# A change to a kernel

A Trainium2 kernel in Tile. Each change is traced through the code before it is run; then its result is given, and at the end why.

## The inputs

From the reference program:

~~~python
D_MODEL = 1024
BATCH = 1
SEQ = 256
DEPTH = 2
GRID_W = 64
CTX_LEN = 256
MIX_WIDTH = D_MODEL
FNET_WIDTH = MIX_WIDTH // 2
FNET_GROUPS = 4
FNET_GROUP_DIM = FNET_WIDTH // FNET_GROUPS
GLA_WIDTH = MIX_WIDTH - FNET_WIDTH
GLA_HEADS = 4
GLA_DV = GLA_WIDTH // GLA_HEADS
GLA_DK = GLA_DV // 2
GLA_QK = GLA_HEADS * GLA_DK
GATE_RANK = 16
GATE_NORMALIZER = 16.0
GLA_CHUNK = 64
D_FF = 2816
N_EXPERTS = 8
TOP_K = 2
EXPERT_FF = 3584
N_DENSE = (DEPTH + 1) // 2
N_MOE = DEPTH // 2
EPS = 1e-6
SPLIT_POINTS = (FNET_WIDTH,
                FNET_WIDTH + GLA_QK,
                FNET_WIDTH + 2 * GLA_QK,
                FNET_WIDTH + 2 * GLA_QK + GLA_WIDTH,
                FNET_WIDTH + 2 * GLA_QK + 2 * GLA_WIDTH,
                FNET_WIDTH + 2 * GLA_QK + 2 * GLA_WIDTH + GATE_RANK)
IN_WIDTH = FNET_WIDTH + 2 * GLA_QK + 2 * GLA_WIDTH + 2 * GATE_RANK
kernel_name = 'hybrid_fnet_gla_moe_dit'
_drawn_inputs = setup_inputs
def setup_inputs(seed: int = 0) -> dict:
    key = jax.random.key(seed)
    ks = jax.random.split(key, 26)
    nrm = lambda k, shape, s: jax.random.normal(k, shape, jnp.float32) * s
    D = D_MODEL
    return {
        'x': nrm(ks[0], (BATCH, SEQ, D), 1.0),
        'c': nrm(ks[1], (BATCH, D), 1.0),
        'ctx': nrm(ks[2], (BATCH, CTX_LEN, D), 1.0),
        'c_ctx': nrm(ks[3], (D,), 1.0),
        'w_mod': nrm(ks[4], (DEPTH, D, 6 * D), 0.5 * D ** -0.5),
        'b_mod': nrm(ks[5], (DEPTH, 6 * D), 0.02),
        'norm_mix_w': 1.0 + nrm(ks[6], (DEPTH, D), 0.02),
        'norm_ffn_w': 1.0 + nrm(ks[7], (DEPTH, D), 0.02),
        'w_in': nrm(ks[8], (DEPTH, D, IN_WIDTH), D ** -0.5),
        'w_gate_f': nrm(ks[9], (DEPTH, GATE_RANK, GLA_QK), GATE_RANK ** -0.5),
        'b_gate_f': nrm(ks[10], (DEPTH, GLA_QK), 0.5),
        'w_gate_b': nrm(ks[11], (DEPTH, GATE_RANK, GLA_QK), GATE_RANK ** -0.5),
        'b_gate_b': nrm(ks[12], (DEPTH, GLA_QK), 0.5),
        'gla_norm_w': 1.0 + nrm(ks[13], (DEPTH, GLA_DV), 0.02),
        'w_out': nrm(ks[14], (DEPTH, MIX_WIDTH, D), MIX_WIDTH ** -0.5),
        'ffn_w1': nrm(ks[15], (N_DENSE, D, D_FF), D ** -0.5),
        'ffn_w3': nrm(ks[16], (N_DENSE, D, D_FF), D ** -0.5),
        'ffn_w2': nrm(ks[17], (N_DENSE, D_FF, D), D_FF ** -0.5),
        'router_w': nrm(ks[18], (N_MOE, D, N_EXPERTS), D ** -0.5),
        'moe_w1': nrm(ks[19], (N_MOE, N_EXPERTS, D, EXPERT_FF), D ** -0.5),
        'moe_w3': nrm(ks[20], (N_MOE, N_EXPERTS, D, EXPERT_FF), D ** -0.5),
        'moe_w2': nrm(ks[21], (N_MOE, N_EXPERTS, EXPERT_FF, D), EXPERT_FF ** -0.5),
        'final_norm_w': 1.0 + nrm(ks[22], (D,), 0.02),
    }
def setup_inputs(seed=0):
    import zlib
    import numpy as np
    out = dict(_drawn_inputs(seed))
    spreads = {}
    factors = {'norm_mix_w': 4.62, 'norm_ffn_w': 3.311, 'gla_norm_w': 8.0, 'final_norm_w': 2.83}
    for name, (base, spread) in spreads.items():
        noise = np.random.default_rng([zlib.crc32(name.encode()), seed]).standard_normal(out[name].shape)
        drawn = base * np.exp(spread * noise) if base else spread * noise
        out[name] = __import__('jax').numpy.asarray(drawn.astype(out[name].dtype))
    for name, factor in factors.items():
        out[name] = (out[name] * factor).astype(out[name].dtype)
    return out
~~~

## The kernel

This version passes the check below. Parts that the changes do not touch are left out, as marked.

~~~python
import math
from contextlib import ExitStack
import numpy as np
import concourse.bass as bass
import concourse.tile as tile
from concourse import mybir
from concourse._compat import with_exitstack
F32 = mybir.dt.float32
F32R = mybir.dt.float32r
BF = mybir.dt.bfloat16
I32 = mybir.dt.int32
U32 = mybir.dt.uint32
AF = mybir.ActivationFunctionType
OP = mybir.AluOpType
PSUM = bass.MemoryType.PSUM
D = 1024
L = 256
KB = 8
# ... lines 19 to 25 left out
NRM, NHM, NLM = 4, 3, 3
U0, Q0, K0, V0, G0, L0 = 0, 512, 768, 1024, 1536, 2048
def host_consts():
    i = np.arange(128)
    ident = np.eye(128)
# ... lines 31 to 60 left out
def hybrid_kernel(ctx: ExitStack, tc: tile.TileContext, a: dict, out: bass.AP, dbg=None, upto="end"):
    nc = tc.nc
    dbg = dbg or {}
    def dump(name, src):
        if name in dbg:
            nc.sync.dma_start(dbg[name], src)
    consts = ctx.enter_context(tc.tile_pool(name="consts", bufs=1))
    modp = ctx.enter_context(tc.tile_pool(name="mods", bufs=1))
    wp = ExitStack()
# ... lines 70 to 88 stand in the diff
        return w2d[r0:r0 + nb * 128, c0:c0 + cols].rearrange("(k p) c -> p k c", p=128)
    def mm3(ps, lh, ll, rh, rl, start, stop):
# ... lines 91 to 98 stand in the diff
    dl_l = cA.tile([128, 2, 512], F32R, name="dl_l")
    dd_h = cA.tile([128, 2, 128], F32R, name="dd_h")
    dd_l = cA.tile([128, 2, 128], F32R, name="dd_l")
    sel = consts.tile([5, 2], F32, name="sel")
# ... lines 103 to 118 stand in the diff
    lfl = cA.tile([33, 512], F32, name="lfl")
    pre = tc.alloc_tile_pool(name="pre", bufs=1, side="right", reuse_waits="tile")
    ps_pre = tc.alloc_tile_pool(name="ps_pre", bufs=1, space=PSUM)
    rows = pre.tile([5, 2048], F32, name="rows")
    nc.scalar.dma_start(rows[4:5, :], a["b_mod"][0:1, 0:2048])
    xin = []
# ... lines 125 to 154 stand in the diff
                kb = 2 * k2 + j
                for t in range(2):
                    nc.tensor.transpose(ps[:, j, t * 128:(t + 1) * 128],
                                        xns[t][:, kb * 128:(kb + 1) * 128], ident)
            for j in range(2):
                kb = 2 * k2 + j
# ... lines 161 to 190 stand in the diff
        for j in range(4):
            b = ch * 4 + j
            nc.tensor.matmul(colps[:, b, :], rows[:, b * 128:(b + 1) * 128], sel, start=True, stop=True)
        if ch % 2:
            s = ch // 2
# ... lines 196 to 202 stand in the diff
    AX0 = acols(0, 0, modc[0], 0)
# ... lines 204 to 210 stand in the diff
    for l in range(2):
        nc.vector.memset(gw[l], 0.0)
# ... lines 213 to 216 left out
    nc.vector.memset(lfl, 1.0)
    ps_pre.release()
    pre.release()
    if upto == "h":
        blkp.release()
        wp.close()
        return
    gp = {}
    def mod_chunk(l, col, n_src, rows_out=None, cols_out=None):
        accs = []
        for x in range(n_src):
            acc = modp.tile([128, 512], F32, name="acc", tag=f"acc{x}", bufs=ACCB)
# ... lines 229 to 242 stand in the diff
                nc.tensor.matmul(ps, ones, accs[x], start=True, stop=True)
                nc.scalar.activation(rows_out[x], ps, AF.Copy)
            else:
                for j in range(4):
# ... lines 247 to 267 stand in the diff
                return False
        return True
    def mixer(l, hb, mx, psp, mods, cat):
        first = l == 0
        seqs = (0, 1) if first else (1,)
        coff = 0 if first else 256
        w = a["w_in"][l]
        ns = len(seqs)
        sb = seqs[0]
# ... lines 277 to 280 left out
        gs = mx.tile([128, ns, 4, 256], F32, name="gs")
        uh = mx.tile([128, 2 * ns, 512], F32R, name="uh")
# ... lines 283 to 315 stand in the diff
                nc.tensor.matmul(z, lfl[:, t * 128:(t + 1) * 128], gw[l], start=True, stop=True)
                tt = temp()
# ... lines 318 to 324 stand in the diff
                for dr in range(2):
                    for c in range(2):
                        o = (dr * 2 + c) * 128
                        nc.tensor.matmul(cps[:, o:o + 128], ls[:, dr * 256 + c * 128:dr * 256 + (c + 1) * 128],
                                         trif if dr == 0 else trib, start=True, stop=True)
                for dr in range(2):
                    nc.scalar.activation(bb[:, t // 2, dr, :, (t % 2) * 128:(t % 2 + 1) * 128],
                                         cps[:, dr * 256:(dr + 1) * 256].rearrange("p (c t) -> p c t", c=2), AF.Copy)
                if t % 2:
                    yield
# ... lines 335 to 341 left out
            def states():
                e = temp().rearrange("p (d c t) -> p d c t", d=2, c=2)
                for dr in range(2):
                    for t in range(2):
                        for c in range(2):
                            b = both if (dr == 0) == (t == 0) else None
                            bias = both[:, 0, dr, c:c + 1] if b is not None else tots[:, 0, dr, c, t:t + 1]
                            nc.scalar.activation(e[:, dr, c, t * 128:(t + 1) * 128],
                                                 bb[:, 0, dr, c, t * 128:(t + 1) * 128],
                                                 AF.Exp, scale=-1.0, bias=bias)
                for dr in range(2):
                    nc.vector.tensor_mul(e[:, dr], e[:, dr], k[:, 0])
                yield
                kt = temp().rearrange("p (d c t x) -> p d c t x", d=2, c=2, t=2)
                for dr in range(2):
                    tp = small2(None)
                    for c in range(2):
                        for t in range(2):
                            o = (c * 2 + t) * 128
                            nc.tensor.transpose(tp[:, o:o + 128], e[:, dr, c, t * 128:(t + 1) * 128], ident)
                    nc.scalar.activation(kt[:, dr].rearrange("p c t x -> p (c t x)"), tp, AF.Copy)
                yield
                for dr in range(2):
                    kv = small2(None)
                    for c in range(2):
                        for t in range(2):
                            nc.tensor.matmul(kv[:, c * 256:(c + 1) * 256], kt[:, dr, c, t, :],
# ... lines 369 to 373 left out
                yield
            def sequence(s):
                ks = k[:, s].rearrange("p c t -> p (c t)")
                qs = q[:, s - sb].rearrange("p c t -> p (c t)")
# ... lines 378 to 428 left out
                for c in range(2):
                    nc.scalar.activation(e[:, 0, c, 0, :], bb[:, s, 0, c, 0:128], AF.Exp, scale=-1.0,
                                         bias=tots[:, s, 0, c, 0:1])
                    nc.scalar.activation(e[:, 0, c, 1, :], bb[:, s, 1, c, 128:256], AF.Exp, scale=-1.0,
                                         bias=tots[:, s, 1, c, 1:2])
# ... lines 434 to 445 left out
                if s == 1:
                    e = temp().rearrange("p (d c t x) -> p d c t x", d=2, c=2, t=2)
                    for dr in range(2):
                        t0 = dr
                        nc.scalar.activation(e[:, dr, :, t0, :], bb[:, 1, dr, :, t0 * 128:(t0 + 1) * 128], AF.Exp)
                        for c in range(2):
                            nc.scalar.activation(e[:, dr, c, 1 - t0, :],
                                                 bb[:, 1, dr, c, (1 - t0) * 128:(2 - t0) * 128], AF.Exp,
                                                 bias=tots[:, 1, dr, c, t0:t0 + 1])
                    ev = e.rearrange("p d c t x -> p d (c t x)")
                    for dr in range(2):
                        nc.vector.tensor_mul(ev[:, dr], ev[:, dr], qs)
# ... lines 458 to 463 stand in the diff
                    for c in range(2):
                        hd = 2 * c + r
# ... lines 466 to 483 left out
                    nc.scalar.activation(rs, ms, AF.Ln, bias=epsc)
                    nc.scalar.activation(rs, rs, AF.Exp, scale=-0.5)
# ... lines 486 to 489 left out
                    nc.vector.tensor_mul(rs, rs, of)
                    yield
# ... lines 492 to 498 stand in the diff
                        o0 = s * 256 - coff
                        hi, lo = cb[:, 0, o0:o0 + 256], cb[:, 1, o0:o0 + 256]
                        yj = y[:, j * 256:(j + 1) * 256]
                        nc.scalar.activation(hi, yj, AF.Copy)
                        nc.vector.tensor_tensor(lo, yj, hi.bitcast(F32), op=OP.subtract)
                    yield
            if first:
                yield from sequence(0)
            yield from states()
            yield from sequence(1)
        def fourier():
            for s in seqs:
                for g2 in range(2):
                    vh = mx.tile([128, 2, 512], F32R, name="vh", tag="vh", bufs=1)
                    vl = mx.tile([128, 2, 512], F32R, name="vl", tag="vl", bufs=1)
                    for j in range(2):
                        g = 2 * g2 + j
                        ps = psp.tile([128, 512], F32, name="mm", tag="mm", bufs=4)
# ... lines 517 to 521 left out
                        nc.vector.tensor_tensor(vl[:, j, :], ps, vh[:, j, :].bitcast(F32), op=OP.subtract)
                    ps = psp.tile([128, 512], F32, name="mm", tag="mm", bufs=4)
                    p2 = ps.rearrange("p (j t) -> p j t", j=2)
                    for r in range(2):
                        mm3(p2, dd_h[:, r, :], dd_l[:, r, :], vh[:, :, r * 256:(r + 1) * 256],
                            vl[:, :, r * 256:(r + 1) * 256], r == 0, r == 1)
                    for j in range(2):
                        cb = cat(2 * g2 + j)
                        o0 = s * 256 - coff
                        hi, lo = cb[:, 0, o0:o0 + 256], cb[:, 1, o0:o0 + 256]
                        nc.scalar.activation(hi, p2[:, j, :], AF.Copy)
                        nc.vector.tensor_tensor(lo, p2[:, j, :], hi.bitcast(F32), op=OP.subtract)
# ... lines 534 to 543 stand in the diff
            nc.scalar.activation(v[:, t, :], ps, AF.Copy)
        def sink_u(t, ps):
            t -= 2 * sb
            nc.scalar.activation(uh[:, t, :], ps, AF.Copy)
# ... lines 548 to 570 stand in the diff
            pull(G, 2)
            pull(mods, 1)
        while pull(G, 1):
            pull(mods, 1)
# ... lines 575 to 599 stand in the diff
        if kb not in cats:
            cats[kb] = blkp.tile([128, 2, 512], F32R, name="blk")
        return cats[kb]
    mx0 = tc.alloc_tile_pool(name="mx0", bufs=1, side="right", reuse_waits="tile")
    ps0 = tc.alloc_tile_pool(name="ps0", bufs=1, space=PSUM, reuse_waits="tile")
    def small(shape):
        return ps0.tile([128, 512], F32, name="sc", tag="sc", bufs=2)
    dlr = mx0.tile([128, 2, 512], F32, name="dlr", tag="e", bufs=3)
    nc.scalar.dma_start(dlr, a["k_dl"])
    nc.scalar.activation(dl_h, dlr, AF.Copy)
# ... lines 610 to 625 left out
        for kb in range(8):
# ... lines 627 to 633 left out
    rxp = tc.alloc_tile_pool(name="rx", bufs=1, side="right", reuse_waits="tile")
    hbp = tc.alloc_tile_pool(name="hb", bufs=8, side="right", reuse_waits="tile")
    rcp = tc.alloc_tile_pool(name="rc", bufs=1, side="right", reuse_waits="tile")
    ff = tc.alloc_tile_pool(name="ff", bufs=1, side="right", reuse_waits="tile")
    resid = {}
    for t in range(4):
        resid[t] = (rcp if t < 2 else rxp).tile([128, D], F32, name=f"resid{t}")
        src = a["ctx"] if t < 2 else a["x"]
        nc.scalar.dma_start(resid[t], src[0, (t % 2) * 128:(t % 2 + 1) * 128, :])
    def norm_pairs(l, which, mc, pool, psp, tag, bufs, blks, off=(0, 256)):
        cols = {0: acols(l, which, mc, 1) if off[0] is not None else None, 1: acols(l, which, mc, 0)}
        xns = {}
        def after(t):
            xns[t] = norm_tile(resid[t], pool)
# ... lines 648 to 659 stand in the diff
            nc.sync.dma_start(dbg["h2"][:, kb], h2[kb].bitcast(F32))
    if upto == "wout0":
        ff.release()
        rcp.release()
        hbp.release()
        rxp.release()
        blkp.release()
        wp.close()
# ... lines 668 to 730 stand in the diff
        for t in range(4):
            nc.sync.dma_start(dbg["r1"][:, t], resid[t])
    psF.release()
    ff.release()
    rcp.release()
    blkp.release()
    if upto == "ffn0":
        hbp.release()
        rxp.release()
        wp.close()
        return
    mx1 = tc.alloc_tile_pool(name="mx1", bufs=1, side="right", reuse_waits="tile")
    ps1 = tc.alloc_tile_pool(name="ps1", bufs=1, space=PSUM, reuse_waits="tile")
    def small(shape):
        return ps1.tile([128, 512], F32, name="sc", tag="sc", bufs=2)
    cats1 = {}
    def cat1(kb):
# ... lines 748 to 759 stand in the diff
    wp.close()
    if "r2" in dbg:
        for t in range(2):
            nc.sync.dma_start(dbg["r2"][:, t], resid[t + 2])
    if upto == "mix1":
# ... lines 765 to 771 stand in the diff
        return psM.tile([128, 512], F32, name="sc", tag="sc", bufs=2)
    rt = mo.tile([128, 320], F32, name="rt")
    nc.scalar.dma_start(rt, bass.AP(tensor=a["k_rt"].tensor, offset=a["k_rt"].offset, ap=[[0, 128], [1, 320]]))
    before = rt[:, 0:64].rearrange("p (e f) -> p e f", e=8)
    iota = rt[:, 64:320]
    rw = mo.tile([128, KB, NE], F32, name="rw")
    nc.scalar.dma_start(rw, a["router_w"][0].rearrange("(k p) e -> p k e", p=128))
    AXM = acols(1, 1, modc[1, 1], 0)
    xh = mo.tile([128, 2, D], F32R, name="xh")
    xl = mo.tile([128, 2, D], F32R, name="xl")
# ... lines 782 to 784 left out
    for k2 in range(4):
        ps = scps().rearrange("p (j t) -> p j t", j=2)
# ... lines 787 to 790 left out
        for j in range(2):
            kb = 2 * k2 + j
            nc.scalar.activation(h2r[:, kb, :], ps[:, j, :], AF.Identity, scale=AXM[0][:, kb:kb + 1],
                                 bias=AXM[1][:, kb:kb + 1])
    for t in range(2):
        for kb in range(KB):
# ... lines 797 to 815 left out
    pp = psM.tile([128, 3, 8], F32, name="pp", tag="y", bufs=2)
# ... lines 817 to 871 left out
                    h32 = mo.tile([128, 256], F32, name="h32", tag="h32", bufs=2)
# ... lines 873 to 916 left out
        for _ in gather(0):
# ... lines 918 to 936 left out
                sil = mo.tile([128, 512], F32, name="sil", tag="sil", bufs=2)
# ... lines 938 to 965 left out
        xn = norm_tile(acc[:, t, :], mo)
# ... lines 967 to 986 left out
~~~

## The check

Each version is built for the chip and then run in the instruction-level simulator with its race detector on. The run must end, and the outputs must be finite and agree with the reference within bounds. A version can fail by a data race, a semaphore race, a deadlock, NaN or inf, wrong values, a read of memory that it has not written, or a refusal by the build. The simulator fills memory that was never written with NaN and refuses most reads of bytes that still belong to an earlier tile. Tile gives a tile its slot at its first write; tiles of one tag take their slots in the order in which the code first writes them, while other ready work may be reordered; a deadlock over slots is found when the kernel is built. The race detector takes semaphore waits and drains, with what follows from them, as order. Queue order serves between TensorE's matmuls and transposes, except in the row-tile case below; on another engine it does not order a compute instruction's write after an earlier compute instruction's read, whatever the distance. It also counts as data races, when nothing orders them, two engines on one PSUM bank and 32-partition quadrant, reads included; two matmuls from different row tiles of one tiling mode into one bank and quadrant; and two Pool instructions in which different Q7 cores both read or both write the same 16 partitions, the cores being counted from each operand's start partition. A wait on an engine's compute instruction covers its earlier compute instructions. Most reads of SBUF or PSUM bytes last written under another tensor's name are refused, padding included.

## Change 1, to the kernel above

~~~diff
--- before.py
+++ after.py
@@ -70,19 +70,20 @@
     wpool = wp.enter_context(tc.tile_pool(name="weights", bufs=1, reuse_waits="tile"))
     cA = wp.enter_context(tc.tile_pool(name="constsA", bufs=1, reuse_waits="tile"))
     blkp = tc.alloc_tile_pool(name="blk", bufs=8, reuse_waits="tile")
-    W = {"pool": wpool, "raw": 3, "hi": 2, "lo": 2}
-    def load_unit(src, shape):
+    W = {"pool": wpool, "n": 1024, "raw": 4, "hi": 3, "lo": 3, "mraw": 3}
+    def load_unit(src, shape, ring="raw"):
         n = shape[0] * shape[1]
-        raw = W["pool"].tile([128, 2048], F32, name="raw", tag="raw", bufs=W["raw"])
+        raw = W["pool"].tile([128, W["n"]], F32, name=ring, tag=ring, bufs=W[ring])
         v = raw[:, :n].rearrange("p (a b) -> p a b", a=shape[0])
         nc.sync.dma_start(v, src)
         return raw, n, shape
     def split_unit(u):
         raw, n, shape = u
-        hi = W["pool"].tile([128, 2048], F32R, name="hi", tag="hi", bufs=W["hi"])
-        lo = W["pool"].tile([128, 2048], F32R, name="lo", tag="lo", bufs=W["lo"])
-        nc.scalar.activation(hi[:, :n], raw[:, :n], AF.Copy)
-        nc.vector.tensor_tensor(lo[:, :n], raw[:, :n], hi[:, :n].bitcast(F32), op=OP.subtract)
+        with tc.high_priority():
+            hi = W["pool"].tile([128, W["n"]], F32R, name="hi", tag="hi", bufs=W["hi"])
+            lo = W["pool"].tile([128, W["n"]], F32R, name="lo", tag="lo", bufs=W["lo"])
+            nc.scalar.activation(hi[:, :n], raw[:, :n], AF.Copy)
+            nc.vector.tensor_tensor(lo[:, :n], raw[:, :n], hi[:, :n].bitcast(F32), op=OP.subtract)
         return (hi[:, :n].rearrange("p (a b) -> p a b", a=shape[0]),
                 lo[:, :n].rearrange("p (a b) -> p a b", a=shape[0]))
     def wsrc(w2d, r0, nb, c0, cols):
@@ -91,8 +92,14 @@
         nc.tensor.matmul(ps, lh, rh, start=start, stop=False)
         nc.tensor.matmul(ps, lh, rl, start=False, stop=False)
         nc.tensor.matmul(ps, ll, rh, start=False, stop=stop)
+    crow = cA.tile([16, 128], F32, name="crow")
+    r = lambda ap: ap.rearrange("(r q) -> r q", q=128)
+    nc.scalar.dma_start(crow[0:8], a["c"].rearrange("b (r q) -> (b r) q", q=128))
+    nc.scalar.dma_start(crow[8:16], r(a["c_ctx"]))
+    prow = cA.tile([34, 128], F32, name="prow")
     sqc = consts.tile([128, 6, 128], F32, name="sqc")
-    nc.scalar.dma_start(sqc, a["k_sq"])
+    nc.gpsimd.dma_start(sqc[:, 0:1, :], a["k_sq"][:, 0:1, :])
+    nc.gpsimd.dma_start(sqc[:, 1:6, :], a["k_sq"][:, 1:6, :])
     ident, trif, trib, onesm, ones, tri1 = (sqc[:, j, :] for j in range(6))
     masks = cA.tile([128, 7, 128], mybir.dt.uint8, name="masks")
     dl_h = cA.tile([128, 2, 512], F32R, name="dl_h")
@@ -103,16 +110,13 @@
     nc.scalar.dma_start(sel, a["k_sel"])
     epsc = consts.tile([128, 1], F32, name="epsc")
     nc.vector.memset(epsc, EPS)
-    prow = cA.tile([50, 128], F32, name="prow")
-    r = lambda ap: ap.rearrange("(r q) -> r q", q=128)
-    nc.scalar.dma_start(prow[0:8], a["c"].rearrange("b (r q) -> (b r) q", q=128))
-    nc.scalar.dma_start(prow[8:16], r(a["c_ctx"]))
-    nc.scalar.dma_start(prow[16:32], a["norm_mix_w"].rearrange("l (r q) -> (l r) q", q=128))
-    nc.scalar.dma_start(prow[32:48], a["norm_ffn_w"].rearrange("l (r q) -> (l r) q", q=128))
-    nc.scalar.dma_start(prow[48:50], a["gla_norm_w"])
-    pcol = consts.tile([128, 50], F32, name="pcol")
+    nc.scalar.dma_start(prow[0:16], a["norm_mix_w"].rearrange("l (r q) -> (l r) q", q=128))
+    nc.scalar.dma_start(prow[16:32], a["norm_ffn_w"].rearrange("l (r q) -> (l r) q", q=128))
+    nc.scalar.dma_start(prow[32:34], a["gla_norm_w"])
+    pcol = consts.tile([128, 34], F32, name="pcol")
     cs = consts.tile([128, 16], F32, name="cs")
     cst = consts.tile([128, KB, 4], F32R, name="cst")
+    cz = consts.tile([128, KB, 4], F32, name="cz")
     gw, gl = {}, {}
     for l in range(2):
         gw[l] = cA.tile([33, 512], F32, name=f"gw{l}")
@@ -125,30 +129,28 @@
     for t in range(4):
         xt = pre.tile([128, D], F32, name=f"xin{t}")
         src = a["ctx"] if t < 2 else a["x"]
-        nc.sync.dma_start(xt, src[0, (t % 2) * 128:(t % 2 + 1) * 128, :])
+        nc.scalar.dma_start(xt, src[0, (t % 2) * 128:(t % 2 + 1) * 128, :])
         xin.append(xt)
-    def rstd_of(ss, nt, pool, n=D):
-        lnv = pool.tile([128, 4], F32, name="lnv", tag="lnv", bufs=2)
-        y = pool.tile([128, 4], F32, name="rsy", tag="rsy", bufs=4)
-        v = pool.tile([128, 4], F32, name="rsv", tag="rsv", bufs=2)
-        t = pool.tile([128, 4], F32, name="rst", tag="rst", bufs=2)
-        lnv, y, v, t = (q[:, :nt] for q in (lnv, y, v, t))
-        nc.scalar.activation(lnv, ss, AF.Ln, scale=1.0 / n, bias=epsc)
-        nc.scalar.activation(y, lnv, AF.Exp, scale=-0.5)
+    def rstd_of(ss, pool, n=D):
+        y = pool.tile([128, 1], F32, name="rsy", tag="rsy", bufs=4)
+        v = pool.tile([128, 1], F32, name="rsv", tag="rsv", bufs=2)
+        t = pool.tile([128, 1], F32, name="rst", tag="rst", bufs=2)
         nc.vector.tensor_scalar(v, ss, 1.0 / n, EPS, op0=OP.mult, op1=OP.add)
-        nc.vector.tensor_mul(t, y, y)
-        nc.vector.tensor_mul(t, t, v)
-        nc.vector.tensor_scalar(t, t, -0.5, 1.5, op0=OP.mult, op1=OP.add)
-        nc.vector.tensor_mul(y, y, t)
+        nc.vector.tensor_scalar(t.bitcast(I32), v.bitcast(I32), 1, None, op0=OP.logical_shift_right)
+        nc.vector.tensor_scalar(y.bitcast(I32), t.bitcast(I32), -1.0, float(0x5F3759DF), op0=OP.mult, op1=OP.add)
+        nc.vector.tensor_scalar(v, v, -0.5, None, op0=OP.mult)
+        for _ in range(3):
+            nc.vector.scalar_tensor_tensor(t, y, v, y, op0=OP.mult, op1=OP.mult)
+            nc.vector.scalar_tensor_tensor(y, t, 1.5, y, op0=OP.add, op1=OP.mult)
         return y
-    def norm_tile(xt, pool, bufs=2):
-        xn = pool.tile([128, D], F32, name="xn", tag="xn", bufs=bufs)
+    def norm_tile(xt, pool, bufs=2, junk=None):
         ss = pool.tile([128, 1], F32, name="ss", tag="ss", bufs=4)
-        nc.scalar.activation(xn, xt, AF.Square, accum_out=ss)
-        y = rstd_of(ss, 1, pool)
+        xn = xt if junk is not None else pool.tile([128, D], F32, name="xn", tag="xn", bufs=bufs)
+        nc.scalar.activation(xn if junk is None else junk, xt, AF.Square, accum_out=ss)
+        y = rstd_of(ss, pool)
         nc.vector.tensor_scalar(xn, xt, y, None, op0=OP.mult)
         return xn
-    def h_pair(xns, blks, seq, acol, bcol, pool, psp, tag, bufs, off=0):
+    def h_pair(xns, blks, acol, bcol, pool, psp, tag, bufs, off=0, mix=(0, 1)):
         for k2 in range(4):
             ps = psp.tile([128, 2, 256], F32, name="tr", tag=tag, bufs=bufs)
             for j in range(2):
@@ -161,30 +163,50 @@
                 dst = blks[kb]
                 hi = dst[:, 0, off:off + 256]
                 lo = dst[:, 1, off:off + 256]
-                nc.scalar.activation(hi, ps[:, j, :], AF.Identity, scale=acol[:, kb:kb + 1],
-                                     bias=bcol[:, kb:kb + 1])
+                ak, bk = acol[:, kb:kb + 1], bcol[:, kb:kb + 1]
                 h32 = pool.tile([128, 256], F32, name="h32", tag="h32", bufs=3)
-                nc.vector.tensor_scalar(h32, ps[:, j, :], acol[:, kb:kb + 1], bcol[:, kb:kb + 1],
-                                        op0=OP.mult, op1=OP.add)
+                if mix[kb % len(mix)]:
+                    nc.scalar.activation(hi, ps[:, j, :], AF.Identity, scale=ak, bias=bk)
+                    nc.vector.tensor_scalar(h32, ps[:, j, :], ak, bk, op0=OP.mult, op1=OP.add)
+                else:
+                    nc.scalar.activation(h32, ps[:, j, :], AF.Identity, scale=ak, bias=bk)
+                    nc.scalar.activation(hi, h32, AF.Copy)
                 nc.vector.tensor_tensor(lo, h32, hi.bitcast(F32), op=OP.subtract)
-    pps = ps_pre.tile([128, 50], F32, name="pps", tag="tr", bufs=3)
-    nc.tensor.transpose(pps, prow, ident[:50, :50])
+    cps_ = ps_pre.tile([128, 16], F32, name="cps", tag="tr", bufs=3)
+    nc.tensor.transpose(cps_, crow, ident[:16, :16])
+    nc.scalar.activation(cs, cps_, AF.Silu)
+    pps = ps_pre.tile([128, 34], F32, name="pps", tag="tr", bufs=3)
+    nc.tensor.transpose(pps, prow, ident[:34, :34])
     nc.vector.tensor_copy(pcol, pps)
-    nc.scalar.activation(cs, pcol[:, 0:16], AF.Silu)
+    nc.vector.memset(cz, 0.0)
+    nc.vector.tensor_copy(cz[:, :, 0], cs[:, 0:8])
+    nc.vector.tensor_copy(cz[:, :, 2], cs[:, 8:16])
     nc.vector.tensor_copy(cst[:, :, 0], cs[:, 0:8])
     nc.vector.tensor_tensor(cst[:, :, 1], cs[:, 0:8], cst[:, :, 0].bitcast(F32), op=OP.subtract)
     nc.vector.tensor_copy(cst[:, :, 2], cs[:, 8:16])
     nc.vector.tensor_tensor(cst[:, :, 3], cs[:, 8:16], cst[:, :, 2].bitcast(F32), op=OP.subtract)
-    xns = [norm_tile(xin[t], pre, 4) for t in range(4)]
     colps = ps_pre.tile([128, 16, 2], F32, name="colps", tag="colps")
     modc = {}
     modc[0] = modp.tile([128, 2, 16], F32, name="modc0")
     for ch in range(4):
+        if ch == 1:
+            xns = [norm_tile(xin[t], pre, junk=ps_pre.tile([128, D], F32, name="junk")) for t in range(4)]
         mps = ps_pre.tile([4, 512], F32, name="mps", tag="mps", bufs=2)
         for q in range(2):
-            hi, lo = split_unit(load_unit(wsrc(a["w_mod"][0], q * 512, 4, ch * 512, 512), (4, 512)))
+            raw = pre.tile([128, 4, 512], F32, name="sraw", tag="sraw", bufs=3)
+            nc.sync.dma_start(raw, wsrc(a["w_mod"][0], q * 512, 4, ch * 512, 512))
+            if ch and q:
+                for k in range(4):
+                    nc.tensor.matmul(mps, cz[:, 4 + k, :], raw[:, k, :], start=False, stop=(k == 3))
+                continue
+            hi = pre.tile([128, 4, 512], F32R, name="shi", tag="shi", bufs=2)
+            lo = pre.tile([128, 4, 512], F32R, name="slo", tag="slo", bufs=2)
+            for j in range(0, 4, 2):
+                nc.scalar.activation(hi[:, j:j + 2, :], raw[:, j:j + 2, :], AF.Copy)
+                nc.vector.tensor_tensor(lo[:, j:j + 2, :], raw[:, j:j + 2, :], hi[:, j:j + 2, :].bitcast(F32),
+                                        op=OP.subtract)
             for k in range(4):
-                kb = q * 4 + k
+                kb = 4 * q + k
                 nc.tensor.matmul(mps, cst[:, kb, :], hi[:, k, :], start=(kb == 0), stop=False)
                 nc.tensor.matmul(mps, cst[:, kb, :], lo[:, k, :], start=False, stop=(kb == 7))
         nc.scalar.activation(rows[0:4, ch * 512:(ch + 1) * 512], mps, AF.Copy)
@@ -196,7 +218,7 @@
             nc.vector.tensor_copy(modc[0][:, :, s * 8:(s + 1) * 8],
                                   colps[:, s * 8:(s + 1) * 8, :].rearrange("p b x -> p x b"))
     def acols(l, which, mc, x):
-        o = (16 if which == 0 else 32) + l * 8
+        o = (0 if which == 0 else 16) + l * 8
         ac = modp.tile([128, 8], F32, name=f"ac{l}{which}{x}")
         nc.vector.scalar_tensor_tensor(ac, mc[:, x, 8:16], 1.0, pcol[:, o:o + 8], op0=OP.add, op1=OP.mult)
         return ac, mc[:, x, 0:8]
@@ -204,7 +226,7 @@
     AC0 = acols(0, 0, modc[0], 1)
     hb = [blkp.tile([128, 2, 512], F32R, name="blk") for _ in range(KB)]
     for s, (ac, bc) in ((0, AC0), (1, AX0)):
-        h_pair(xns[2 * s:2 * s + 2], hb, s, ac, bc, pre, ps_pre, "tr", 3, off=s * 256)
+        h_pair(xns[2 * s:2 * s + 2], hb, ac, bc, pre, ps_pre, "tr", 3, off=s * 256)
     if "h" in dbg:
         for kb in range(KB):
             nc.sync.dma_start(dbg["h"][:, kb], hb[kb].bitcast(F32))
@@ -229,14 +251,16 @@
             nc.gpsimd.memset(acc, 0.0)
             nc.scalar.dma_start(acc[0:1, :], a["b_mod"][l:l + 1, col:col + 512])
             accs.append(acc)
-        for q in range(2):
-            raw, n, shape = load_unit(wsrc(a["w_mod"][l], q * 512, 4, col, 512), (4, 512))
-            rv = raw.rearrange("p (a b) -> p a b", a=4)
-            for k in range(4):
-                kb = q * 4 + k
+        for q in range(4):
+            raw, n, shape = load_unit(wsrc(a["w_mod"][l], q * 256, 2, col, 512), (2, 512), ring="mraw")
+            rv = raw.rearrange("p (a b) -> p a b", a=2)
+            for k in range(2):
+                kb = q * 2 + k
                 for x in range(n_src):
                     nc.vector.scalar_tensor_tensor(accs[x], rv[:, k, :], cs[:, x * 8 + kb:x * 8 + kb + 1],
                                                    accs[x], op0=OP.mult, op1=OP.add)
+            if q < 3:
+                yield
         for x in range(n_src):
             ps = small([128, 512])
             if rows_out is not None:
@@ -247,21 +271,21 @@
                     nc.tensor.matmul(ps[:, j:j + 1], accs[x][:, j * 128:(j + 1) * 128], ones[:, 0:1],
                                      start=True, stop=True)
                 nc.vector.tensor_copy(cols_out[x], ps[:, 0:4])
+        yield
     def g_mod(l, which, n_src):
         col = (2 if which == 1 else 5) * D
-        tag = "gB" if (l, which) == (1, 1) else "g"
-        pool = rxp if tag == "gB" else modp
+        tag = f"g{l}{which}" if l else "g"
+        pool = rxp if l else modp
         gp[l, which] = [pool.tile([128, D], F32, name="g", tag=f"{tag}{x}", bufs=1) for x in range(n_src)]
         for hh in range(2):
-            mod_chunk(l, col + hh * 512, n_src, rows_out=[g[:, hh * 512:(hh + 1) * 512] for g in gp[l, which]])
-            yield
+            yield from mod_chunk(l, col + hh * 512, n_src,
+                                 rows_out=[g[:, hh * 512:(hh + 1) * 512] for g in gp[l, which]])
     def s_mod(l, which, n_src):
         mc = modp.tile([128, 2, 16], F32, name="modc", tag="modc", bufs=2)
         modc[l, which] = mc
         for ch in range(4):
-            mod_chunk(l, (0 if which == 0 else 3) * D + ch * 512, n_src,
-                      cols_out=[mc[:, x, ch * 4:(ch + 1) * 4] for x in range(n_src)])
-            yield
+            yield from mod_chunk(l, (0 if which == 0 else 3) * D + ch * 512, n_src,
+                                 cols_out=[mc[:, x, ch * 4:(ch + 1) * 4] for x in range(n_src)])
     def pull(gen, n):
         for _ in range(n):
             if next(gen, StopIteration) is StopIteration:
@@ -283,33 +307,54 @@
         ul = mx.tile([128, 2 * ns, 512], F32R, name="ul")
         def feat(c0, ncol, s0, sink):
             n = 512 - s0 * 256
-            hi, lo = split_unit(load_unit(wsrc(w, 0, 8, c0, ncol), (8, ncol)))
-            for c in range((ncol + 127) // 128):
-                m = min(128, ncol - c * 128)
-                ps = psp.tile([128, 512], F32, name="mm", tag="mm", bufs=4)
+            nb = ncol // 128
+            ps = [psp.tile([128, 512], F32, name="mm", tag="mm", bufs=4) for _ in range(nb)]
+            for qd in range(2):
+                hi, lo = split_unit(load_unit(wsrc(w, qd * 512, 4, c0, ncol), (4, ncol)))
+                for c in range(nb):
+                    for j in range(4):
+                        kb = qd * 4 + j
+                        mm3(ps[c][:, :n], hi[:, j, c * 128:(c + 1) * 128], lo[:, j, c * 128:(c + 1) * 128],
+                            hb[kb][:, 0, s0 * 256:], hb[kb][:, 1, s0 * 256:], kb == 0, kb == KB - 1)
+                    if qd:
+                        sink(c, ps[c][:, :n])
+                yield
+        def gates_keys():
+            ps = [psp.tile([128, 512], F32, name="mm", tag="mm", bufs=4) for _ in range(3)]
+            ul = split_unit(load_unit(wsrc(w, 0, 8, L0, 32), (8, 32)))
+            uk = [split_unit(load_unit(wsrc(w, qd * 512, 4, K0, 256), (4, 256))) for qd in range(2)]
+            for s in range(2):
+                ts = slice(s * 256, (s + 1) * 256)
                 for kb in range(KB):
-                    mm3(ps[:m, :n], hi[:, kb, c * 128:c * 128 + m], lo[:, kb, c * 128:c * 128 + m],
-                        hb[kb][:, 0, s0 * 256:], hb[kb][:, 1, s0 * 256:], kb == 0, kb == KB - 1)
-                sink(c, ps[:m, :n])
+                    rh, rl = hb[kb][:, 0, ts], hb[kb][:, 1, ts]
+                    mm3(ps[0][:32, ts], ul[0][:, kb, :], ul[1][:, kb, :], rh, rl, kb == 0, kb == KB - 1)
+                    for c in range(2):
+                        kh, kl = (u[:, kb % 4, c * 128:(c + 1) * 128] for u in uk[kb // 4])
+                        mm3(ps[1 + c][:, ts], kh, kl, rh, rl, kb == 0, kb == KB - 1)
+                nc.scalar.activation(lfl[0:32, ts], ps[0][:32, ts], AF.Copy)
+                for c in range(2):
+                    nc.scalar.activation(k[:, s, c, :], ps[1 + c][:, ts], AF.Copy)
+                yield
         def tok(c0, tiles, sink):
             pss = {}
             for t in tiles:
                 pss[t] = psp.tile([128, 512], F32, name="mm", tag="mm", bufs=4)
-            for qd in range(2):
-                hi, lo = split_unit(load_unit(wsrc(w, qd * 512, 4, c0, 512), (4, 512)))
+            for qd in range(4):
+                hi, lo = split_unit(load_unit(wsrc(w, qd * 256, 2, c0, 512), (2, 512)))
                 for t in tiles:
-                    for j in range(4):
-                        kb = qd * 4 + j
+                    for j in range(2):
+                        kb = qd * 2 + j
                         mm3(pss[t], hb[kb][:, 0, t * 128:(t + 1) * 128], hb[kb][:, 1, t * 128:(t + 1) * 128],
                             hi[:, j, :], lo[:, j, :], kb == 0, kb == KB - 1)
-                if qd:
-                    for t in tiles:
+                    if qd == 3:
                         sink(t, pss[t])
                 yield
         def temp(bufs=3):
             return mx.tile([128, 1024], F32, name="e", tag="e", bufs=bufs)
         def small2(shape, n=512):
             return psp.tile([128, n], F32, name="sc", tag="sc", bufs=2)
+        def exp_ln():
+            return tc.keep_in_program_order(nc.scalar.preload_act_table_set("natural_log_exp_and_others"))
         def gla():
             for t in range(4):
                 z = small2(None)
@@ -318,7 +363,11 @@
                 t1 = tt[:, 0:512]
                 ls = tt[:, 512:1024]
                 nc.scalar.activation(t1, z, AF.Abs)
-                nc.scalar.activation(t1, t1, AF.Exp, scale=-1.0)
+                if t == 0:
+                    with tc.issue_after(exp_ln().ins):
+                        nc.scalar.activation(t1, t1, AF.Exp, scale=-1.0)
+                else:
+                    nc.scalar.activation(t1, t1, AF.Exp, scale=-1.0)
                 nc.scalar.activation(t1, t1, AF.Ln, bias=1.0)
                 nc.vector.scalar_tensor_tensor(ls, z, 0.0, t1, op0=OP.min, op1=OP.subtract)
                 cps = small2(None)
@@ -458,6 +507,10 @@
                     qq = ev
                 while not gate:
                     yield
+                if s == sb:
+                    with tc.high_priority():
+                        gv = gs.rearrange("p s h t -> p (s h t)")
+                        nc.scalar.activation(gv, gv, AF.Silu)
                 for r in range(2):
                     o = psp.tile([128, 2, 256], F32, name="o", tag="o", bufs=2)
                     r0 = r * 64
@@ -492,7 +545,7 @@
                     y = sq
                     nc.vector.scalar_tensor_tensor(y.rearrange("p (j t) -> p j t", j=2),
                                                    rs.rearrange("p (j t) -> p j t", j=2),
-                                                   pcol[:, 48 + l:49 + l], gs[:, s - sb, r::2, :],
+                                                   pcol[:, 32 + l:33 + l], gs[:, s - sb, r::2, :],
                                                    op0=OP.mult, op1=OP.mult)
                     for j in range(2):
                         cb = cat(4 + j * 2 + r)
@@ -534,10 +587,6 @@
                     yield
         gate = []
         s0 = 0 if first else 1
-        def sink_l(c, ps):
-            nc.scalar.activation(lfl[0:32, :], ps, AF.Copy)
-        def sink_k(c, ps):
-            nc.scalar.activation(k[:, :, c, :], ps.rearrange("p (s t) -> p s t", t=256), AF.Copy)
         def sink_q(c, ps):
             nc.scalar.activation(q[:, :, c, :], ps.rearrange("p (s t) -> p s t", t=256), AF.Copy, scale=0.125)
         def sink_v(t, ps):
@@ -548,23 +597,24 @@
             nc.vector.tensor_tensor(ul[:, t, :], ps, uh[:, t, :].bitcast(F32), op=OP.subtract)
         def sink_g(c0):
             def f(c, ps):
-                nc.scalar.activation(gs[:, :, c0 + c, :], ps.rearrange("p (s t) -> p s t", t=256), AF.Silu)
+                nc.scalar.activation(gs[:, :, c0 + c, :], ps.rearrange("p (s t) -> p s t", t=256), AF.Copy)
             return f
-        feat(L0, 32, 0, sink_l)
-        feat(K0, 256, 0, sink_k)
-        feat(Q0, 256, s0, sink_q)
         G = gla()
-        pull(G, 2)
         tl = (0, 1, 2, 3) if first else (2, 3)
+        for _ in gates_keys():
+            pull(mods, 2)
+        for _ in feat(Q0, 256, s0, sink_q):
+            pull(G, 1)
+            pull(mods, 2)
         for _ in tok(V0, (0, 1, 2, 3), sink_v):
-            pull(G, 2)
+            pull(G, 1)
             pull(mods, 1)
         for c0 in range(2):
-            feat(G0 + c0 * 256, 256, s0, sink_g(2 * c0))
-            pull(G, 2)
-            pull(mods, 1)
+            for _ in feat(G0 + c0 * 256, 256, s0, sink_g(2 * c0)):
+                pull(G, 1)
+                pull(mods, 1)
         for _ in tok(U0, tl, sink_u):
-            pull(G, 2)
+            pull(G, 1)
             pull(mods, 1)
         gate.append(1)
         for _ in fourier():
@@ -575,25 +625,26 @@
         for d_, t_ in (("q", q), ("k", k), ("bb", bb), ("v", v), ("gs", gs)):
             if f"{d_}{l}" in dbg:
                 nc.sync.dma_start(dbg[f"{d_}{l}"], t_)
-    def w_out(l, cat, tiles, psp, resid, gx, tmp, tag, t0, after=None, mods=iter(())):
-        for hh in range(2):
-            cc = slice(hh * 512, (hh + 1) * 512)
-            pss = {t: psp.tile([128, 512], F32, name="mm", tag=tag, bufs=4) for t in tiles}
-            for qd in range(2):
-                hi, lo = split_unit(load_unit(wsrc(a["w_out"][l], qd * 512, 4, hh * 512, 512), (4, 512)))
-                for t in tiles:
-                    ts = slice((t - t0) * 128, (t - t0 + 1) * 128)
-                    for j in range(4):
-                        kb = qd * 4 + j
-                        mm3(pss[t], cat(kb)[:, 0, ts], cat(kb)[:, 1, ts], hi[:, j, :], lo[:, j, :],
-                            kb == 0, kb == 7)
-                    if qd:
-                        tm = tmp()
-                        nc.vector.tensor_mul(tm, pss[t], gx[0 if t >= 2 else 1][:, cc])
-                        nc.vector.tensor_add(resid[t][:, cc], resid[t][:, cc], tm)
-                        if hh and after:
-                            after(t)
-                pull(mods, 1)
+    def w_out(l, cat, seqs, psp, resid, gx, tmp, coff, after=None):
+        for s in seqs:
+            tiles = (2 * s, 2 * s + 1)
+            for hh in range(2):
+                cc = slice(hh * 512, (hh + 1) * 512)
+                pss = {t: psp.tile([128, 512], F32, name="mm", tag="mm", bufs=4) for t in tiles}
+                for qd in range(4):
+                    hi, lo = split_unit(load_unit(wsrc(a["w_out"][l], qd * 256, 2, hh * 512, 512), (2, 512)))
+                    for t in tiles:
+                        ts = slice(t * 128 - coff, (t + 1) * 128 - coff)
+                        for j in range(2):
+                            kb = qd * 2 + j
+                            mm3(pss[t], cat(kb)[:, 0, ts], cat(kb)[:, 1, ts], hi[:, j, :], lo[:, j, :],
+                                kb == 0, kb == 7)
+                        if qd == 3:
+                            tm = tmp()
+                            nc.vector.tensor_mul(tm, pss[t], gx[1 - s][:, cc])
+                            nc.vector.tensor_add(resid[t][:, cc], resid[t][:, cc], tm)
+                            if hh and after:
+                                after(t)
     ACCB = 1
     cats = {}
     def cat0(kb):
@@ -648,12 +699,12 @@
             if t % 2:
                 s = t // 2
                 ac, bc = cols[s]
-                h_pair([xns[t - 1], xns[t]], blks, s, ac, bc, pool, psp, tag, bufs, off=off[s])
+                h_pair([xns[t - 1], xns[t]], blks, ac, bc, pool, psp, tag, bufs, off=off[s], mix=(0, 0, 1))
         return after
     h2 = [hbp.tile([128, 2, 512], F32R, name="hbk") for _ in range(KB)]
     after = norm_pairs(0, 1, modc[0, 1], ff, ps0, "sc", 2, h2)
-    w_out(0, cat0, (0, 1, 2, 3), ps0, resid, gp[0, 1],
-          lambda: ff.tile([128, 512], F32, name="tm", tag="tm", bufs=2), "mm", 0, after)
+    w_out(0, cat0, (0, 1), ps0, resid, gp[0, 1],
+          lambda: ff.tile([128, 512], F32, name="tm", tag="tm", bufs=2), 0, after)
     ps0.release()
     if "h2" in dbg:
         for kb in range(8):
@@ -668,63 +719,58 @@
         return
     psF = tc.alloc_tile_pool(name="psF", bufs=1, space=PSUM, reuse_waits="tile")
     def small(shape):
-        return psF.tile([128, 512], F32, name="sc", tag="sc", bufs=1)
+        return psF.tile([128, 512], F32, name="mm", tag="mm", bufs=4)
     def mods1():
         yield from g_mod(0, 2, 2)
         yield from s_mod(1, 0, 2)
         yield from g_mod(1, 1, 1)
         yield from s_mod(1, 1, 1)
+        yield from g_mod(1, 2, 1)
     m1 = mods1()
     h1 = []
     def after1(t):
         if not h1:
             h1.extend(hbp.tile([128, 2, 512], F32R, name="hbk") for _ in range(KB))
-            h1.append(norm_pairs(1, 0, modc[1, 0], ff, psF, "sc", 1, h1))
+            h1.append(norm_pairs(1, 0, modc[1, 0], ff, psF, "mm", 4, h1))
         h1[KB](t)
     groups = [(0, 8), (8, 8), (16, 6)]
     for gi, (f0, nf) in enumerate(groups):
         hT = []
-        for p in range(nf // 2):
-            f = f0 + 2 * p
-            w1 = split_unit(load_unit(wsrc(a["ffn_w1"][0], 0, 8, f * 128, 256), (8, 256)))
-            w3 = split_unit(load_unit(wsrc(a["ffn_w3"][0], 0, 8, f * 128, 256), (8, 256)))
-            p1, p3 = {}, {}
-            for wi, (w, pp) in enumerate(((w1, p1), (w3, p3))):
-                for c in range(2):
-                    pp[c] = psF.tile([128, 512], F32, name="mm", tag="mm", bufs=3)
+        for f in range(f0, f0 + nf):
+            ws = [split_unit(load_unit(wsrc(a[n][0], 0, 8, f * 128, 128), (8, 128))) for n in ("ffn_w1", "ffn_w3")]
+            pp = [psF.tile([128, 512], F32, name="mm", tag="mm", bufs=4) for _ in range(2)]
+            for ts in ((slice(0, 256), slice(256, 512)) if f == 0 else (slice(0, 512),)):
+                for (wh, wl), p in zip(ws, pp):
                     for kb in range(KB):
-                        mm3(pp[c], w[0][:, kb, c * 128:(c + 1) * 128], w[1][:, kb, c * 128:(c + 1) * 128],
-                            h2[kb][:, 0, :], h2[kb][:, 1, :], kb == 0, kb == KB - 1)
-                    if wi == 0:
-                        sil = ff.tile([128, 512], F32, name="sil", tag="sil", bufs=3)
-                        nc.scalar.activation(sil, pp[c], AF.Silu)
-                        pp[c] = sil
-                    else:
-                        sil = p1[c]
-                        nc.vector.tensor_mul(sil, sil, pp[c])
-                        hb_ = blkp.tile([128, 2, 512], F32R, name="blk")
-                        nc.scalar.activation(hb_[:, 0, :], sil, AF.Copy)
-                        nc.vector.tensor_tensor(hb_[:, 1, :], sil, hb_[:, 0, :].bitcast(F32), op=OP.subtract)
-                        hT.append(hb_)
-            pull(m1, 1)
-        for hh in range(2):
-            cc = slice(hh * 512, (hh + 1) * 512)
-            pss = [psF.tile([128, 512], F32, name="y", tag="y", bufs=4) for _ in range(4)]
-            quads = [(j, min(4, nf - j)) for j in range(0, nf, 4)]
-            for j0, nj in quads:
-                hi, lo = split_unit(load_unit(wsrc(a["ffn_w2"][0], (f0 + j0) * 128, nj, hh * 512, 512), (nj, 512)))
-                for t in range(4):
-                    ts = slice(t * 128, (t + 1) * 128)
-                    for j in range(nj):
-                        mm3(pss[t], hT[j0 + j][:, 0, ts], hT[j0 + j][:, 1, ts], hi[:, j, :], lo[:, j, :],
-                            j0 + j == 0, j0 + j == nf - 1)
-                    if j0 + nj == nf:
-                        tm = ff.tile([128, 512], F32, name="tm", tag="tm", bufs=2)
-                        nc.vector.tensor_mul(tm, pss[t], gp[0, 2][0 if t >= 2 else 1][:, cc])
-                        nc.vector.tensor_add(resid[t][:, cc], resid[t][:, cc], tm)
-                        if gi == 2 and hh == 1:
-                            after1(t)
-                pull(m1, 1)
+                        mm3(p[:, ts], wh[:, kb, :], wl[:, kb, :], h2[kb][:, 0, ts], h2[kb][:, 1, ts],
+                            kb == 0, kb == KB - 1)
+            sil = ff.tile([128, 512], F32, name="sil", tag="sil", bufs=3)
+            nc.scalar.activation(sil, pp[0], AF.Silu)
+            nc.vector.tensor_mul(sil, sil, pp[1])
+            hb_ = blkp.tile([128, 2, 512], F32R, name="blk")
+            nc.scalar.activation(hb_[:, 0, :], sil, AF.Copy)
+            nc.vector.tensor_tensor(hb_[:, 1, :], sil, hb_[:, 0, :].bitcast(F32), op=OP.subtract)
+            hT.append(hb_)
+            pull(m1, 2)
+        last = gi == 2
+        for tiles in (((0, 1), (2, 3)) if last else ((0, 1, 2, 3),)):
+            for hh in range(2):
+                cc = slice(hh * 512, (hh + 1) * 512)
+                pss = {t: psF.tile([128, 512], F32, name="y", tag="y", bufs=4) for t in tiles}
+                for j0 in range(0, nf, 2):
+                    hi, lo = split_unit(load_unit(wsrc(a["ffn_w2"][0], (f0 + j0) * 128, 2, hh * 512, 512), (2, 512)))
+                    for t in tiles:
+                        ts = slice(t * 128, (t + 1) * 128)
+                        for j in range(2):
+                            mm3(pss[t], hT[j0 + j][:, 0, ts], hT[j0 + j][:, 1, ts], hi[:, j, :], lo[:, j, :],
+                                j0 + j == 0, j0 + j == nf - 1)
+                        if j0 + 2 == nf:
+                            tm = ff.tile([128, 512], F32, name="tm", tag="tm", bufs=2)
+                            nc.vector.tensor_mul(tm, pss[t], gp[0, 2][0 if t >= 2 else 1][:, cc])
+                            nc.vector.tensor_add(resid[t][:, cc], resid[t][:, cc], tm)
+                            if last and hh == 1:
+                                after1(t)
+                    pull(m1, 1)
     while pull(m1, 1):
         pass
     if "r1" in dbg:
@@ -748,12 +794,9 @@
         if kb not in cats1:
             cats1[kb] = hbp.tile([128, 2, 512], F32R, name="hbk")
         return cats1[kb]
-    m2 = g_mod(1, 2, 1)
-    mixer(1, h1[:KB], mx1, ps1, m2, cat1)
-    while pull(m2, 1):
-        pass
-    w_out(1, cat1, (2, 3), ps1, resid, gp[1, 1],
-          lambda: mx1.tile([128, 1024], F32, name="e", tag="e", bufs=3)[:, 0:512], "mm", 2)
+    mixer(1, h1[:KB], mx1, ps1, iter(()), cat1)
+    w_out(1, cat1, (1,), ps1, resid, [gp[1, 1][0]],
+          lambda: mx1.tile([128, 1024], F32, name="e", tag="e", bufs=3)[:, 0:512], 256)
     ps1.release()
     mx1.release()
     hbp.release()
@@ -765,7 +808,7 @@
         rxp.release()
         return
     wm = ctx.enter_context(tc.tile_pool(name="weightsM", bufs=1, reuse_waits="tile"))
-    W.update({"pool": wm, "raw": NRM, "hi": NHM, "lo": NLM})
+    W.update({"pool": wm, "n": 2048, "raw": NRM, "hi": NHM, "lo": NLM})
     mo = tc.alloc_tile_pool(name="moe", bufs=1, side="right", reuse_waits="tile")
     psM = ctx.enter_context(tc.tile_pool(name="psM", bufs=1, space=PSUM, reuse_waits="tile"))
     def scps():
~~~

### Trace

1. Hunks in order.
- `W`/`load_unit`/`split_unit`: tiles shrink to 1024 fp32; tags raw 4, hi 3, lo 3, and a new ring `mraw` 3; the split runs at high priority.
- `crow`, `prow`, `sqc`: c rows go to their own [16,128] tile, `pcol` shrinks to 34 columns, `cz` is new, `sqc` loads through gpsimd in two parts.
- `rstd_of`/`norm_tile`: integer-seed Newton; in place with a PSUM `junk` tile.
- `h_pair`: `mix` chooses the engine for h32.
- Start-up modulation: `sraw`/`shi`/`slo` in `pre`, with plain fp32 matmuls for ch 1–3, q 1.
- `acols` offsets; `mod_chunk`, `g_mod`, `s_mod` become finer generators.
- `feat`, `gates_keys`, `tok`: smaller units, more yields.
- `gla`: table preload; Silu of `gs` moved after the gate.
- `w_out`, the FFN loops, `psF` tags, `g_mod(1,2,1)` moved earlier; W reset to 2048 for the MoE.

2. Do all weight units fit 1024? `(8,32)` = 256, `(4,256)` = 1024, `(2,512)` = 1024, `(8,128)` = 1024. In `mod_chunk`, `raw` [128,1024] with `a=2` gives 512 columns, which matches. The MoE sets `"n": 2048` again. `gates_keys` holds one `ul` and two `uk` splits at once: three hi and three lo against 3 slots. The `pull(mods, 2)` between uses only `mraw`, acc and `small`, so no fourth hi precedes release.

3. PSUM in `ps_pre`: tr 3 banks, colps 1, mps 2, junk 1024 fp32 = 4 KiB = 2 banks. That is 8 of 8. ScalarE writes fp32 into junk, a 4-byte dtype, legal in PSUM. The four junk tiles follow each other through one slot and nothing reads them.

4. New operands. `crow` rows 0–7 and 8–15 are both loaded before `transpose(cps_, crow, ident[:16, :16])`; ident lies in `sqc[:, 0]`, written by the first gpsimd DMA. `prow` rows 0:16, 16:32, 32:34 cover 34; `acols` uses 0 and 16, the GLA norm uses `32 + l`. These agree. `cz` is zeroed, then columns 0 and 2 take cs.

5. `mps` group: for ch 1, q 0 issues `start=(kb == 0)` and kb 0–3 without stop; q 1 adds four fp32 matmuls with `cz[:, 4 + k, :]`, stop at k 3. Columns 1 and 3 of cz are zero, so rows 1 and 3 keep only the low parts of kb 0–3, and `sel` still adds pairs as before. For ch 0 both halves are split. The values stay right.

6. `rstd_of`: v = mean + eps; t = bits >> 1; y = magic − t. VectorE computes the `mult` and `add` of magic − t in fp32, so the seed loses some low bits, harmless to an estimate. Then v becomes −v/2, t = y·v·y, y = (t + 1.5)·y, three times, which converges to fp32 accuracy. In place `xn = xt` reads the sum first, as `y` depends on `ss`.

7. Half-bank groups: `gates_keys` finishes columns 0–255 of each of three banks before s = 1 starts 256–511. By the Trainium skill's PSUM page, a starting matmul clears bits over the bank but not data; the first half is complete by then, so it survives. The ScalarE reads of half 0 share the bank with later matmuls; Tile serializes such a same-bank pair of two engines within one tile. FFN f = 0 has the same shape.

8. psF: mm 4 + y 4 = 8 banks. Each f uses two mm tiles, consumed before `pull(m1, 2)`; `small` and `h_pair` take single mm tiles consumed before the next yield. No held ring appears.

9. Are modulations ready? `g_mod` for one layer is 2 chunks × 4 yields = 8; `s_mod` is 16. `mods1` totals 8+16+8+16+8 = 56. Group 0 pulls 16 before its w2, so `gp[0, 2]` (8) is written. By the first `after1`, pulls are 24+24+12 = 60 at least, so `modc[1, 0]` and all others exist. `gp[1, 2]` lives in rxp, which stays open for the MoE.

10. `w_out`: s = 1 gives `gx[0]`, s = 0 gives `gx[1]`, as before; layer 1 has coff 256, so t 2 maps to column 0. `after(t)` follows hh 1, when both halves of resid are done. In the FFN's last group h2 has no more readers when h1 takes the hbk slots.

11. `gs` Silu sits after `while not gate`, and gate follows both G feats; s == sb is the first sequence, so it runs once, before `y` reads gs. The Exp at t 0 is queued behind the preload; the page gives no rule against that.

12. Is v read before `sink_v` in mixer 1? G steps: 1 and 2 in `feat(Q0)`; V0 pulls once per qd, steps 3, 4, 5, then the sinks at qd 3, then 6. The printed yields give t 1, t 3, then states: e, kt, kv. Without another yield, kv is step 5, ahead of `sink_v`, where the old pairs put step 5 after the sinks. One yield among lines 335–341 moves kv to step 6, after them. The kv operand (line 369) and lines 335–341 are left out, so this stays open and is not settled here.

13. In mixer 0, sequence(0) comes before states, and states then follow the gate, so v is complete. Scores need q and k: both are written before step 3. The mm slots held by `tok` could matter only to unseen lines.

14. Space during `pre`: rows 8, xin 16, sraw 24, shi 16, slo 16, h32 3 KiB, about 84, beside weights 52 and blk 32. The constants are not added here, so the total is not formed.

15. Weighing: no printed line shows a certain failure. The riskiest new access is kv's presumed read of v at a pull before qd 3; its closing line would lie among those left out. The other risky one, the shared-bank halves, closes with each half's `kb == KB - 1` stop. The forecast is a pass, with that reservation.

Verdict before the run: it passes the check (chance of passing: 63 in 100).

### Result

The version read memory that it had not written, or went out of bounds.

~~~text
RuntimeError: Attempt to read data for sbuf tensor v_5581 (id: 782) accessed memory that's potentially conflicting with
  - blk_4907 (line 750, id: 659)
  - blk_4986 (line 750, id: 670)
~~~

## Trying a fix

Step 12 left this open. `v_5581` is mixer 1's `v`; both `blk` tiles named held those bytes before. The run bears out its count without a further yield: kv at pull 5, after `qd` 2, before any `sink_v`. Repair: kv must await four sinks, whatever the pull count.

~~~diff
--- before.py
+++ after.py
@@ -411,4 +411,6 @@
                     nc.scalar.activation(kt[:, dr].rearrange("p c t x -> p (c t x)"), tp, AF.Copy)
                 yield
+                while len(vt) < 4:
+                    yield
                 for dr in range(2):
                     kv = small2(None)
@@ -587,4 +589,5 @@
                     yield
         gate = []
+        vt = []
         s0 = 0 if first else 1
         def sink_q(c, ps):
@@ -592,4 +595,5 @@
         def sink_v(t, ps):
             nc.scalar.activation(v[:, t, :], ps, AF.Copy)
+            vt.append(t)
         def sink_u(t, ps):
             t -= 2 * sb
~~~

In mixer 1 pull 5 now only yields, and pull 6, after the four sinks at `qd == 3`, writes kv from a complete `v`. Mixer 0 reaches `states` after its gate, so nothing moves there. No tile or byte is added; `kt` lives one pull longer within the three `e` slots. A later fault in `w_out` or the MoE could still show, since the run stopped here, but the reordering itself restores the old order. Chance of passing: 85 in 100.

The patched version passed the check.

The run bears out that kv must follow the sinks of the `v` tiles it reads. That it must await all four is more than the printed code shows: `states()` works on sequence 0 with `t in range(2)`, so kv probably reads only tiles 0 and 1, but line 369 is left out. That the operand on line 369 is `v` was read from the message, and the pass fits it; the patched version was not run on a chip. The patch cures the fault: the sinks share one trip, so waiting for all four costs mixer 1 only a kv one pull later. In mixer 0, `sequence(0)` still reads `q` in order by pull count alone.

## Why change 1 failed

Tile orders accesses as the code traces them, so a read traced before its write gets old bytes; the message shows that rule at work. The kernel before the change yielded once before its sinks and pulled G twice per trip: steps 3 and 4 came first, and kv fell at step 5, after them. A chip, not run, would multiply stale FFN data into the state.

The trace in hindsight. Step 12 reached the place and counted correctly: "Without another yield, kv is step 5, ahead of `sink_v`". It then called the matter open, and step 15 turned that into a pass with "no printed line shows a certain failure". The pass rested on some further yield among the lines left out.

The printed code held stronger evidence. The diff halves the pull from 2 to 1 but doubles the trips in `tok` with the sinks still last, so G advances three steps before them instead of two. No printed line makes kv wait for v: `while not gate` stands in `sequence`, and the printed lines of `states()` have no such loop. Step 13 rightly cleared mixer 0 on exactly that gate, which makes its absence in mixer 1 the sign to follow.

Step 9's "60 at least" is a loose bound: the pulls before the first `after1` are 16+8+16+8+12+3+2 = 65. The start-up modulation of step 5 stayed as it was in the patched version, which passed.

To carry over. When a change alters how often a consumer generator is pulled between a producer's yields, recount which pull emits each read against the write, in every call variant, including the one that skips a gated phase. If only the count orders them and the count comes out early, forecast the unwritten read.
